# A change to a kernel

A Trainium2 kernel in raw Bass. Each change is traced through the code before it is run; then its result is given, and at the end why.

## The inputs

From the reference program:

~~~python
D_MODEL = 1024
BATCH = 1
SEQ = 256
DEPTH = 1
N_HEADS = 8
HEAD_DIM = 64
N_KV = 2
GQA = N_HEADS // N_KV
CMP_BLOCK = 32
CMP_STRIDE = 16
SLC_BLOCK = 64
N_SLC = 16
WINDOW = 512
Q_BLOCK = 128
SLC_Q_BLOCK = 64
FORCE_SCORE = 1e4
SCALE = 1.0 / math.sqrt(HEAD_DIM)
CONV_WIDTH = D_MODEL
CONV_K = 3
D_FF = 4 * D_MODEL
EPS = 1e-6
NEG_INF = -1e30
QW = N_HEADS * HEAD_DIM
KVW = N_KV * HEAD_DIM
SPLITS = (QW, KVW, KVW, KVW, KVW, KVW, KVW, 3 * N_HEADS,
          CONV_WIDTH, CONV_WIDTH, CONV_WIDTH, D_MODEL, D_MODEL)
PROJ_WIDTH = sum(SPLITS)
SPLIT_POINTS = tuple(int(v) for v in np.cumsum(SPLITS)[:-1])
N_MEM = 256
CONV_CH = D_MODEL
CONV_WIDTH_2 = 31
HEAD_DIM_2 = D_MODEL // N_HEADS
ATTN_W = N_HEADS * HEAD_DIM_2
IDX_HEADS = 8
IDX_DIM = 64
TOPK_MAX = 256
X_HEADS = 4
X_HEAD_DIM = 128
X_W = X_HEADS * X_HEAD_DIM
D_FF_2 = 4 * D_MODEL
IN_SIZES = (CONV_CH, CONV_CH, ATTN_W, ATTN_W, ATTN_W, IDX_HEADS * IDX_DIM, IDX_DIM, IDX_HEADS, D_MODEL, D_MODEL)
def setup_inputs(seed=0):
    out = dict(first_inputs(seed))
    for name, value in second_inputs(seed + 1).items():
        if name != "x":
            out[name + "_2"] = value
    return out
def setup_inputs(seed=0):
    import zlib
    import numpy as np
    out = dict(_drawn_inputs(seed))
    spreads = {}
    factors = {'q_norm_g': 3.203,
     'k_norm_g': 3.974,
     'cmp_pos_k': 8.0,
     'norm_mix_g_2': 5.628,
     'b_gate_2': 8.0,
     'conv_b_2': 6.58,
     'conv_ln_g_2': 8.0,
     'conv_ln_b_2': 8.0,
     'norm_x_g_2': 8.0,
     'norm_mem_g_2': 8.0,
     'norm_ffn_g_2': 11.317,
     'norm_final_g_2': 8.061}
    for name, (base, spread) in spreads.items():
        noise = np.random.default_rng([zlib.crc32(name.encode()), seed]).standard_normal(out[name].shape)
        drawn = base * np.exp(spread * noise) if base else spread * noise
        out[name] = __import__('jax').numpy.asarray(drawn.astype(out[name].dtype))
    for name, factor in factors.items():
        out[name] = (out[name] * factor).astype(out[name].dtype)
    return out
~~~

## The kernel

This version passes the check below. Parts that the changes do not touch are left out, as marked.

~~~python
import itertools
from contextlib import ExitStack
import numpy as np
import concourse.bass as bass
from concourse import mybir
F32 = mybir.dt.float32
F32R = mybir.dt.float32r
ALU = mybir.AluOpType
ACT = mybir.ActivationFunctionType
AX = mybir.AxisListType
P = 128
D = 1024
# ... lines 13 to 28 left out
N_X, N_MEM, N_2, N_MIX, N_XA, N_FFN, N_END = range(7)
T_X, T_M1, T_MEM, T_2, T_MIX, T_M2, T_XA, T_FFN = range(8)
POW = {n: i for i, n in enumerate((N_X, N_MEM, N_MIX, N_XA, N_END))}
END_PARTS = (((1, 1, 0, 512), (1, 2, 512, 1024)), ((0, 1, 0, 320), (1, 3, 640, 1024), (0, 2, 320, 640)))
TURN = {s: i for i, s in enumerate((T_M1, T_2, T_MIX, T_M2, T_XA, T_FFN))}
GAIN = {T_X: "norm1", T_MEM: "normmem", T_2: "norm2", T_MIX: "normmix", T_XA: "normx", T_FFN: "normffn"}
PE_CONV = 5
HALVES = ("b1_c0", "mk", "b2_cg0", "b2_ca0")
def build(nc, A, out):
    ctx = ExitStack()
    with ctx:
        def sb(name, cols, dt=F32):
            return ctx.enter_context(nc.sbuf_tensor(name, [P, cols], dt))
        def sem(name):
            return ctx.enter_context(nc.semaphore(name))
# ... lines 44 to 46 left out
        XT = sb("XT", 8 * 512, F32R)
        ZO = sb("ZO", 16 * 512, F32R)
        ZT, OT = ZO[:, 0:8 * 512], ZO[:, 8 * 512:16 * 512]
        X = sb("X", 2 * D)
# ... lines 51 to 54 left out
        PB = [ctx.enter_context(nc.psum_tensor(f"pb{i}", [P, 512], F32)) for i in range(8)]
# ... lines 56 to 65 left out
        KXT = work(0, "KXT", 1024)[:, :].rearrange("p (h n) -> p h n", h=4)
# ... lines 67 to 112 left out
        QX = work(W0, "QX", 1024)[:, :].rearrange("p (h n) -> p h n", h=4)
        S5 = work(W0 + 1024, "S5", 2048)[:, :].rearrange("p (i n) -> p i n", i=4)
        P5 = work(W0 + 6144, "P5", 2048)[:, :].rearrange("p (i n) -> p i n", i=4)
# ... lines 116 to 124 left out
        st_end = [0]
        def st(n):
            st_end[0] += n
            assert st_end[0] <= 800
            return ST[:, st_end[0] - n:st_end[0]]
        NS = [{(t, i): st(1) for t in range(2) for i in range(2)} for _ in range(7)]
# ... lines 131 to 137 stand in the diff
        ggv = GG.rearrange("p (t b h) -> p t b h", t=2, b=3)
        CM, CSUM, CRI, CGI = st(16), st(16), st(16), st(16)
        KSS, KSA, KRS = st(1)[0:30, :], st(1)[0:30, :], st(1)[0:30, :]
        IM, INM, ISM, IRI, IGI = ([st(2) for _ in range(4)] for _ in range(5))
        M8 = [[st(8), st(8)] for _ in range(2)]
        WI = st(16)
        units = []
        first, count, kind = {}, {}, {}
        order = []
        def group(name, how, w, n0, n=512, kts=8, kt0=0):
            first[name], count[name], kind[name] = len(units), kts // 2, how
            order.append(name)
            for k in range(0, kts, 2):
                a = w[(kt0 + k) * P:(kt0 + k + 2) * P, n0:n0 + n].rearrange("(k p) n -> p k n", p=P)
                units.append(([(a, 0, n)], 2, n))
        w_in, w_in2 = A["w_in"], A["w_in_2"]
        group("b1_q", "rows", w_in, 0)
        group("b1_kv", "rows", w_in, 512)
# ... lines 156 to 176 left out
        group("mv", "rows", A["wx_kv_2"], 512)
        def conv_groups(i):
            group(f"b2_cg{i}", "cols", w_in2, 1024 + 512 * i)
            group(f"b2_ca{i}", "cols", w_in2, 512 * i)
        conv_groups(0)
        group("b2_qi", "cols", w_in2, 5120)
        ki = w_in2[:, 5632:5696].rearrange("(k p) n -> p k n", p=P)
        wi = w_in2[:, 5696:5704].rearrange("(k p) n -> p k n", p=P)
        first["b2_ki"], count["b2_ki"], kind["b2_ki"] = len(units), 1, "one"
        order.append("b2_ki")
        units.append(([(ki, 0, 64), (wi, 64, 8)], 8, 72))
        conv_groups(1)
        for nm, o in (("k", 3072), ("q", 2048)):
            for i in range(2):
                group(f"b2_{nm}{i}", "cols", w_in2, o + 512 * i)
        for nm, o in (("v", 4096), ("gc", 5704), ("ga", 6728)):
            for i in range(2):
                group(f"b2_{nm}{i}", "rows", w_in2, o + 512 * i)
# ... lines 195 to 205 stand in the diff
        NU = len(units)
        raw_in = [sem(f"raw_landed{i}") for i in range(NRAW)]
        landed, n_raw = [], [0] * NRAW
        for u, (parts, _, _) in enumerate(units):
            n_raw[u % NRAW] += 16 * len(parts)
            landed.append(n_raw[u % NRAW])
        hi, lo = sem("w_hi_made"), sem("w_lo_made")
        unit_done, tile_done = sem("unit_done"), sem("tile_done")
        out_a, out_d = sem("tile_out_act"), sem("tile_out_dve")
        by_act = {"b1_q", "b1_kv", "b1_w", "b1_c1", "b1_gb0", "b1_gb1", "b1_ga0", "b1_ga1", "mv", "b2_cg1", "b2_qi", "b2_ki", "b2_k0", "b2_k1", "b2_q0", "b2_q1", "b2_v0", "b2_v1"}
        tile_at, out_at, bank_of, bank_free = {}, {}, {}, {}
        n_tile, n_out, begin, left = 0, {"a": 0, "d": 0}, 0, [None] * 4
        for name in order:
            end = (unit_done, first[name] + count[name])
            n = {"rows": 2, "cols": 4, "one": 1, "down": 2 if "_dn7" in name else 0}[kind[name]]
# ... lines 221 to 232 stand in the diff
                    bank_of[name, t] = 4 + 2 * int(name[-1]) + t
                    continue
                b = (begin + t) % 4
                bank_of[name, t], bank_free[name, t], left[b] = b, left[b], out_at[name, t]
            begin += n if kind[name] in ("rows", "one") else 0
        x_in, mem_in = [sem("x_landed0"), sem("x_landed1")], [sem("mem_landed0"), sem("mem_landed1")]
        xt_in = [sem(f"x_columns_landed{i}") for i in range(4)]
        mt_in, kx_scaled = sem("mem_columns_landed"), sem("cross_keys_scaled")
        dr_made, rx_done, rx_out = sem("factor_diagonals"), sem("factor_rows"), sem("factor_rows_copied")
        cst_in, prm_in, cb_in, wc_in = sem("consts_landed"), sem("params_landed"), sem("consts2_landed"), sem("wcmp_landed")
        left_out, halves_in, gs_made = sem("left_halves_copied"), sem("halves_multiplied"), sem("conv_gates_made")
        zeros = sem("zeros_made")
        first_in, first_k = [sem(f"first_k_tile_landed{u}") for u in range(3)], [sem(f"first_k_tile_made{u}") for u in range(3)]
        bg_in, gf_in, stored = sem("gate_bias_landed"), sem("final_gain_landed"), sem("stored")
        end_tile, end_x, end_g, end_upper = sem("end_tile"), sem("end_x"), sem("end_gained"), sem("end_upper_columns_added")
# ... lines 248 to 253 stand in the diff
        for s in range(8):
            for j in range(4):
                t_at[s, j] = t_at.get((s, j - 1) if j else (s - 1, 3), 0) + (2 if s in GAIN else 1)
        def t_ready(s):
            def ready(kt):
                if s in GAIN:
                    return t_lo, t_at[s, kt // 2] - 1 + kt % 2
                return t_lo, t_at[s, kt // 2]
            return ready
        dve_step, act_step = sem("dve_step"), sem("act_step")
        q_sq, q_mean, q_rs, q_scaled, g_exp, g_made = (sem(x) for x in (
            "q_squares", "q_mean", "q_factor", "q_scaled", "gate_exp", "gate_made"))
        qk_t, qk_out, k_twice = sem("qk_turned"), sem("qk_copied"), sem("keys_twice")
        kcv_out, kct_zero, kp_made, comp, kc_out, kc_mean, kc_rs, kc_scaled, kc_t, kct_out = (sem(x) for x in (
            "kcv_copied", "kct_zeroed", "kp_made", "compressed", "kc_copied", "kc_mean", "kc_factor", "kc_scaled", "kc_turned", "kct_copied"))
        cs_done, cs_sub, cs_exp, cs_p, pc_t, pc_out = (sem(x) for x in (
            "cmp_scores", "cmp_less_max", "cmp_exp", "cmp_p", "cmp_p_turned", "cmp_p_copied"))
        sc_done, sc_max, sc_exp, sc_ri, sc_p, pt_done, pt_out, pv_done = (sem(x) for x in (
            "scores", "scores_max", "scores_exp", "scores_factor", "scores_p", "p_turned", "p_copied", "pv_summed"))
        sc_biased = sem("scores_biased")
        pair_done, o_hi, o_lo = sem("pair_summed"), sem("o_hi_made"), sem("o_lo_made")
        z_hi, z_lo = sem("z_hi_made"), sem("z_lo_made")
        gate, mixed = sem("gates_made"), sem("mixed")
        right, h_sq, h_hi, h_lo = sem("right_half_copied"), sem("h_squared"), sem("h_hi_made"), sem("h_lo_made")
        ix_done, ix_relu, ix_sum, sel_made = sem("index_scores"), sem("index_relu"), sem("index_summed"), sem("selection")
        wi_t, wi_out, ki_moved = sem("wi_turned"), sem("wi_copied"), sem("ki_moved")
        wq_made, u4_zero, cv_done, y_made, cv_out = (sem(x) for x in (
            "conv_blocks_made", "u4_zeroed", "conv_tile_done", "y_made", "conv_copied"))
        u4_in = sem("u4_landed")
        ln_tiles, ln_sum, ln_mu, ln_sub, ln_sq, ln_sqs, ln_var, ln_sd, ln_norm, silu_done = (sem(x) for x in (
            "ln_tiles_summed", "ln_summed", "ln_mean", "ln_less_mean", "ln_square", "ln_squares_summed", "ln_var", "ln_sd",
            "ln_normed", "silu_done"))
        xs_done, xs_neg, xs_exp, xs_p, xp_t, xp_out, xv_done = (sem(x) for x in (
# ... lines 287 to 298 left out
        def sync_program(e):
            xv = A["x"].rearrange("o (t p) d -> p (o t) d", p=P)
            memv = A["mem_2"].rearrange("o (t p) d -> p (o t) d", p=P)
            def load(u):
                parts, nk, n = units[u]
                view = raw[u % NRAW][:, 0:nk * n].rearrange("p (k n) -> p k n", k=nk)
                for src, c0, w in parts:
                    e.dma_start(view[:, :, c0:c0 + w], src).then_inc(raw_in[u % NRAW], 16)
            def load_columns(i):
                a, b = ((0, 264), (264, 520), (520, 1032), (1032, 2056))[i]
                e.dma_start(XG[:, a:b], A[f"xt{i}"]).then_inc(xt_in[i], 16)
            def load_k(u, k):
                e.dma_start(raw[u][:, 512 * k:512 * k + 512], A["w_first"][2 * u + k]).then_inc(raw_in[u] if k else first_in[u], 16)
# ... lines 312 to 323 left out
            for u in range(NRAW, NU):
                if u in (6, 7):
                    t = u - 6
                    e.dma_start(X[:, t * D:t * D + D], xv[:, t, :]).then_inc(x_in[t], 16)
                if u == 8:
                    e.dma_start(CST[:, :], A["consts"]).then_inc(cst_in, 16)
                if u == 9:
                    e.dma_start(PR[:, 8:NPRM], A["params"][:, 8:NPRM]).then_inc(prm_in, 16)
                if u == 13:
                    e.dma_start(WC, A["wcmp"].rearrange("p (w j e) -> p w j e", w=2, j=16)).then_inc(wc_in, 16)
                if u == 16:
                    e.dma_start(CB[:, :], A["consts2"]).then_inc(cb_in, 16)
                if u == b1 + 46:
                    e.wait_ge(pv_done, 16)
                    e.dma_start(MT[:, :], A["memt"]).then_inc(mt_in, 16)
# ... lines 339 to 354 left out
                if u == f2 + 24:
                    e.wait_ge(xv_done, 4)
                    e.dma_start(GF[:, :], A["norm_final_g_2"].broadcast_to([P, D])).then_inc(gf_in, 16)
# ... lines 358 to 366 left out
        def tensor_program(e):
            def mm(o, l, r, start, stop):
                return e.matmul(o, l, r, start=start, stop=stop, skip_group_check=True)
            def turn(o, s):
                n = s.shape[0]
                return e.transpose(o, s, ident[0:n, 0:n])
            def weights(u):
                e.wait_ge(lo, u + 1)
                return weight_tiles(u)
            def weight_tiles(u):
                _, nk, n = units[u]
                return (whi[u % NW][:, 0:nk * n].rearrange("p (k n) -> p k n", k=nk),
                        wlo[u % NW][:, 0:nk * n].rearrange("p (k n) -> p k n", k=nk))
            def wait_bank(name, t):
                if bank_free[name, t]:
                    e.wait_ge(*bank_free[name, t])
            def first_rows(name, T):
                for u in range(count[name] - 1):
                    h, l = weight_tiles(u)
                    for k in range(2):
                        kt = 2 * u + k
                        e.wait_ge(*((hi, u + 1) if k else (first_k[u], 1)))
                        for part in range(2):
                            e.wait_ge((t_hi, t_lo)[part], kt + 1)
# ... lines 391 to 399 left out
                    i.then_inc(unit_done, 1)
            def rows(name, T, ready, *sides, begin=0):
                last = count[name] - 1
                for q in range(begin, count[name]):
# ... lines 404 to 406 left out
                    for t, k in ([(t, k) for t in range(2) for k in range(2)] if q == last else
# ... lines 408 to 418 left out
                        if k == 1 and t == 1:
                            i.then_inc(unit_done, 1)
                        elif q == last and k == 1:
                            i.then_inc(tile_done, 1)
                    for s in sides:
                        next(s, None)
            def cols_pair(name, T, ready, *sides):
                last = count[name] - 1
                for q in range(count[name]):
# ... lines 428 to 445 left out
                    for f in range(4):
                        if by_tile:
                            long_products(f)
                        for k in range(2):
                            kt = 2 * q + k
                            i = mm(PB[bank_of[name, f]][:, 0:256], l[:, k, f * P:f * P + P],
                                   T[:, kt * 512:kt * 512 + 256], False, q == last and k == 1)
                        if f == 3:
                            i.then_inc(unit_done, 1)
                        elif q == last:
                            i.then_inc(tile_done, 1)
                    for s in sides:
# ... lines 458 to 464 stand in the diff
                        o = PB[bank_of[name, f]][:, 0:256]
                        if q == 0:
                            wait_bank(name, f)
                        for k in range(2):
                            kt = 2 * q + k
                            if f == 0:
                                e.wait_ge(*ready(kt))
                            a = kt * 512
                            mm(o, h[:, k, f * P:f * P + P], T[:, a:a + 256], kt == 0, False)
                            mm(o, h[:, k, f * P:f * P + P], T[:, a + 256:a + 512], False, False)
                            i = mm(o, l[:, k, f * P:f * P + P], T[:, a:a + 256], False, q == last and k == 1)
                        if f == 3:
                            i.then_inc(unit_done, 1)
                        elif q == last:
                            i.then_inc(tile_done, 1)
                    for s in sides:
                        next(s, None)
            def turn_tiles(s, j, src, free=None):
                if free:
                    e.wait_ge(*free)
                for k in range(2):
                    for t in range(2):
                        c = t * D + (2 * j + k) * P
                        i = turn(PB[4 + j][:, k * 256 + t * P:k * 256 + t * P + P], src[:, c:c + P])
                i.then_inc(turned, 1)
            def now(steps):
                for _ in steps:
# ... lines 492 to 497 left out
                e.wait_ge(cst_in, 16)
                e.wait_ge(dr_made, 2)
                mm(PB[4][:, 0:256], ones, DR[:, :], True, True).then_inc(rx_done, 1)
                yield
            def turn_block1():
                yield
                for j in range(2):
                    e.wait_ge(mixed, 2)
                    turn_tiles(T_M1, j, GB)
                    yield
                yield
                for j in range(2, 4):
                    e.wait_ge(mixed, 4)
                    turn_tiles(T_M1, j, GB)
                yield
                e.wait_ge(t_lo, t_at[T_M1, 0])
                e.wait_ge(dr_made, 4)
                mm(PB[4][:, 0:256], ones, DR[:, :], True, True).then_inc(rx_done, 1)
                for _ in range(4):
                    yield
                e.wait_ge(rx_out, 2)
                for j in range(2):
                    e.wait_ge(*out_at["b1_wo0", 1])
                    turn_tiles(T_2, j, X, (t_lo, t_at[T_M1, j]))
                    yield
                yield
                for j in range(2, 4):
                    e.wait_ge(*out_at["b1_wo1", 1])
                    turn_tiles(T_2, j, X, (t_lo, t_at[T_M1, j]))
                yield
            def turn_mix():
                for _ in range(3):
                    yield
                for j in range(4):
                    rows_scaled(j)
                    turn_tiles(T_MIX, j, XS, out_at[f"f1_dn7_{j // 2}", j % 2])
                yield
            def turn_block2():
                yield
                for j in range(2):
                    e.wait_ge(mixed, 6)
                    turn_tiles(T_M2, j, GC2, (ln_var, 1))
                    yield
                yield
                for j in range(2, 4):
                    e.wait_ge(mixed, 8)
                    turn_tiles(T_M2, j, GC2)
                for _ in range(5):
                    yield
                for j in range(2):
                    e.wait_ge(*out_at["b2_wm0", 1])
                    turn_tiles(T_XA, j, X, (t_lo, t_at[T_M2, j]))
                    yield
                yield
                for j in range(2, 4):
                    e.wait_ge(*out_at["b2_wm1", 1])
                    turn_tiles(T_XA, j, X, (t_lo, t_at[T_M2, j]))
                yield
            def turn_ffn():
                for j in range(2):
                    e.wait_ge(*out_at["xo0", 1])
                    turn_tiles(T_FFN, j, X, (o_lo, 12 + j + 1))
                yield
                yield
                for j in range(2, 4):
                    e.wait_ge(*out_at["xo1", 1])
                    turn_tiles(T_FFN, j, X, (o_lo, 12 + j + 1))
                yield
            def attention1():
                for s in range(STEPS1):
# ... lines 568 to 586 left out
                    if s == 6:
                        e.wait_ge(kc_scaled, 1)
                        e.wait_ge(kcv_out, 4)
                        turn(PB[7][:, 0:30], KCN[0:30, :]).then_inc(kc_t, 1)
# ... lines 591 to 802 left out
            i.then_inc(unit_done, 1)
            side, taps = attention2(), conv_taps()
            for name in ("b2_cg1", "b2_ca1", "b2_k0", "b2_k1", "b2_q0", "b2_q1"):
                cols(name, XT, ready, side, taps)
# ... lines 807 to 812 left out
            now(side)
            for i in range(2):
                rows(f"b2_wa{i}", OT, lambda kt: (o_lo, 4 + kt + 1), norm)
            now(norm)
            rows("b2_wc0", ZT, lambda kt: (z_lo, 8 + kt + 1))
            side = turn_block2()
# ... lines 819 to 825 stand in the diff
                e.wait_ge(*out_at["xq", h])
                e.wait_ge(kx_scaled, 4)
                for t in range(2):
                    i = mm(o[:, 256 * t:256 * t + 256], QX[:, h, t * P:t * P + P], KXT[:, h, :], t == 0, t == 1)
                i.then_inc(xs_done, 1)
            def cross_turn(h):
# ... lines 832 to 838 stand in the diff
                e.wait_ge(xp_out, h + 1)
# ... lines 840 to 871 stand in the diff
            side = turn_ffn()
            rows("xo1", OT, lambda kt: (o_lo, 12 + kt + 1), side)
            ffn("f2", T_FFN, side)
        def scalar_program(e):
            n_act = [0]
            def step(i):
                i.then_inc(act_step, 1)
                n_act[0] += 1
            def copy(o, i, scale=1.0):
                return e.activation(o, i, ACT.Copy, scale=scale)
            made = [0]
            def make_hi():
                u = made[0]
                if u == NU:
                    return
                made[0] += 1
                _, nk, n = units[u]
                c = nk * n
                e.wait_ge(raw_in[u % NRAW], landed[u])
                if u >= NW:
                    e.wait_ge(unit_done, u - NW + 1)
                copy(whi[u % NW][:, 0:c], raw[u % NRAW][:, 0:c]).then_inc(hi, 1)
            owed = [0]
# ... lines 895 to 907 left out
            def copy_col(name, f, dst):
                e.wait_ge(*tile_at[name, f])
                copy(dst, PB[bank_of[name, f]][:, 0:256]).then_inc(out_a, 1)
# ... lines 911 to 913 left out
            def copy_left(name, f, dst):
                e.wait_ge(*tile_at[name, f])
                copy(dst, PB[bank_of[name, f]][:, 0:256]).then_inc(left_out, 1)
            def copy_out(name, t, dst, scale=1.0):
                e.wait_ge(*tile_at[name, t])
                copy(dst, PB[bank_of[name, t]][:, 0:units[first[name]][2]], scale).then_inc(out_a, 1)
            def norm_square(n, src, i, t, dump=None):
                a = t * D + 512 * i
                e.activation(in_xs(i, t) if dump is None else dump, src[:, a:a + 512], ACT.Square,
                             accum_out=NS[n][t, i]).then_inc(squares, 1)
            def in_xs(i, t):
                return XS[:, t * D + 512 * i:t * D + 512 * i + 512]
            def make_t_hi(s, j, T):
# ... lines 927 to 932 left out
                else:
                    d = T[:, 2 * j * 512:(2 * j + 2) * 512].rearrange("p (k h n) -> p k h n", k=2, h=2)
                    copy(d[:, :, 0, :], PB[4 + j][:, :].rearrange("p (k n) -> p k n", k=2)).then_inc(t_hi, 1)
# ... lines 936 to 1019 left out
            def head_squares(n):
                c0, nh, a = ((0, 8, 0), (768, 2, 1024), (1024, 2, 1280))[n]
# ... lines 1022 to 1024 left out
            def attention1():
                e.activation(GE.rearrange("p (t n) -> p t n", t=2), QKV[:, :, 1280:1304], ACT.Exp,
                             scale=-1.0).then_inc(g_exp, 1)
# ... lines 1028 to 1066 left out
            def exps(j, base):
                post = 2.0 ** -(head_of(j)[0] + 1) if base == 0 else 1.0
                e.wait_ge(sc_max, base + j + 1)
                for t, (c0, c1) in enumerate(SEG):
                    i = e.activation(SM[j % 4][:, c0:c1], SM[j % 4][:, c0:c1], ACT.Exp, bias=INM[j % 4][:, t:t + 1],
                                     scale=post, accum_out=ISM[j % 4][:, t:t + 1])
# ... lines 1073 to 1122 left out
            def attention2():
                for s in range(46):
# ... lines 1125 to 1127 left out
                    if s % 2 == 0 and 2 <= s < 10:
                        for h in (s - 2, s - 1):
# ... lines 1130 to 1132 left out
                            e.activation(SM[h % 4][:, :], PB[4 + h % 2][:, 0:384], ACT.Relu,
                                         scale=0.125).then_inc(ix_relu, 1)
# ... lines 1135 to 1144 left out
            def conv_outs():
                for _ in range(16):
                    yield
                for n in range(8 - PE_CONV):
                    e.wait_ge(cv_done, n + 1)
                    e.activation(YC[:, PE_CONV + n, :], PB[6 + n % 2][:, 0:256], ACT.Identity,
                                 bias=prm("convb2", PE_CONV + n)).then_inc(cv_out, 1)
                    yield
                    yield
            def conv_norm():
# ... lines 1155 to 1168 left out
                for f in range(8):
                    e.activation(YC[:, f, :], YC[:, f, :], ACT.Silu, scale=prm("lng", f),
                                 bias=prm("lnb", f)).then_inc(silu_done, 1)
# ... lines 1172 to 1188 left out
            for j in range(4):
                for k in range(2):
# ... lines 1191 to 1196 left out
                    if j < 3:
                        e.wait_ge(raw_in[j] if k else first_in[j], 16)
                        copy(whi[j][:, 512 * k:512 * k + 512], raw[j][:, 512 * k:512 * k + 512]).then_inc(
# ... lines 1200 to 1202 left out
            for n, (name, c0, w) in enumerate((("b1_q", 0, 512), ("b1_kv", 512, 512), ("b1_w", 1024, 280))):
# ... lines 1204 to 1212 left out
                for t in range(2):
                    e.wait_ge(factor, t + 1)
# ... lines 1215 to 1230 left out
            for nm, G in (("ga", GA), ("gb", GB)):
                for i in range(2):
# ... lines 1233 to 1235 left out
                    for t in range(2):
                        g = G[:, t * D + 512 * i:t * D + 512 * i + 512]
                        if nm == "gb" and i:
                            e.wait_ge(*tile_at["b1_gb1", t])
                            e.activation(g, PB[bank_of["b1_gb1", t]][:, :], ACT.Sigmoid, scale=NR[N_X][t]).then_inc(out_a, 1)
# ... lines 1241 to 1265 left out
            for t in range(2):
                e.wait_ge(factor, 2 * POW[N_MEM] + t + 1)
# ... lines 1268 to 1278 left out
            copy(KW[0:72, :], PB[bank_of["b2_ki", 0]][0:72, 0:256]).then_inc(out_a, 1)
# ... lines 1280 to 1300 left out
            run("b2_wa0", norm)
            sigmoid(GC2, lambda t: out_at["b2_gc1", t])
            sigmoid(GA2, lambda t: out_at["b2_ga1", t])
            run("b2_wa1", norm)
            run("b2_wc0", norm)
            now(norm)
# ... lines 1307 to 1320 stand in the diff
                for t in range(2):
                    i = e.activation(S5[:, h, 256 * t:256 * t + 256], PB[4 + h][:, 256 * t:256 * t + 256], ACT.Exp,
                                     bias=INM[h][:, t:t + 1], scale=XR[:, t:t + 1], accum_out=ISM[h][:, t:t + 1])
# ... lines 1324 to 1340 stand in the diff
            e.activation(DG[0:1, 256:257], DG[0:1, 257:258], ACT.Sqrt)
            ffn("f2", side)
            def end_square(n, t, a, b, acc):
                e.wait_ge(end_x, n)
                e.activation(MSQ[:, a:b], X[:, t * D + a:t * D + b], ACT.Square, accum_out=acc).then_inc(end_sq, 1)
            def end_factor_root(t, last):
                e.wait_ge(end_sum, t + 1)
                e.activation(NMEAN[N_END][t], last, ACT.Sqrt, bias=NSUM[N_END][t]).then_inc(end_root, 1)
            def end_scale(t):
                e.wait_ge(end_g, t + 1)
                e.wait_ge(factor, 2 * POW[N_END] + t + 1)
                for i, n, a, b in END_PARTS[t]:
                    if i == 1:
                        copy(XS[:, t * D + a:t * D + b], XS[:, t * D + a:t * D + b], NR[N_END][t]).then_inc(end_out[1], 1)
                if t == 1:
                    _, n, a, b = END_PARTS[1][1]
# ... lines 1357 to 1368 left out
        def vector_program(e):
            n_dve = [0]
            def step(i):
                i.then_inc(dve_step, 1)
                n_dve[0] += 1
            def after_step():
                e.wait_ge(dve_step, n_dve[0])
            made = [0]
            def make_lo():
                u = made[0]
                if u == NU:
                    return
                made[0] += 1
                _, nk, n = units[u]
                c = nk * n
                e.wait_ge(hi, u + 1)
                e.tensor_tensor(wlo[u % NW][:, 0:c], raw[u % NRAW][:, 0:c], whi[u % NW][:, 0:c].bitcast(F32),
                                ALU.subtract).then_inc(lo, 1)
            owed = [0]
# ... lines 1388 to 1408 left out
            def mean(n, t, sums):
                e.wait_ge(squares, sums)
                step(e.tensor_tensor(NSUM[n][t], NS[n][t, 0], NS[n][t, 1], ALU.add))
                after_step()
                e.tensor_scalar(NMEAN[n][t], NSUM[n][t], 1.0 / D, EPS, ALU.mult, ALU.add).then_inc(summed, 1)
            def norm_rows(n, src, dst):
                for t in range(2):
                    mean(n, t, 4 * n + 3 + t)
                for i in range(2):
                    for t in range(2):
                        if i == 0:
                            e.wait_ge(factor, 2 * POW[n] + t + 1)
                        c = slice(t * D + 512 * i, t * D + 512 * i + 512)
                        e.tensor_scalar(dst[:, c], src[:, c], NR[n][t], None, ALU.mult).then_inc(scaled, 1)
# ... lines 1423 to 1431 left out
            def make_t_lo(s, j, T):
                e.wait_ge(t_hi, t_at[s, j])
                if s in GAIN:
                    for k in range(2):
                        a = (2 * j + k) * 512
                        e.scalar_tensor_tensor(
                            out=T[:, a + 256:a + 512], in0=PB[4 + j][:, k * 256:k * 256 + 256],
                            scalar=prm(GAIN[s], 2 * j + k), in1=T[:, a:a + 256].bitcast(F32), op0=ALU.mult,
                            op1=ALU.subtract).then_inc(t_lo, 1)
                else:
                    d = T[:, 2 * j * 512:(2 * j + 2) * 512].rearrange("p (k h n) -> p k h n", k=2, h=2)
                    e.tensor_tensor(d[:, :, 1, :], PB[4 + j][:, :].rearrange("p (k n) -> p k n", k=2),
                                    d[:, :, 0, :].bitcast(F32), ALU.subtract).then_inc(t_lo, 1)
            def turn_block1():
                for t in range(2):
                    e.wait_ge(factor, 2 * POW[N_MEM] + t + 1)
                    e.tensor_scalar(DR[:, t * P:t * P + P], ident, NR[N_MEM][t], None, ALU.mult).then_inc(dr_made, 1)
# ... lines 1449 to 1459 left out
                for j in range(4):
                    for kt in (2 * j, 2 * j + 1):
                        a = kt * 512
                        e.wait_ge(t_hi, t_at[T_MEM, j] - 1 + kt % 2)
                        e.scalar_tensor_tensor(out=OT[:, a + 256:a + 512], in0=MT[:, kt * 256:kt * 256 + 256],
                                               scalar=prm(GAIN[T_MEM], kt), in1=OT[:, a:a + 256].bitcast(F32),
                                               op0=ALU.mult, op1=ALU.subtract).then_inc(t_lo, 1)
# ... lines 1467 to 1474 left out
            def turn_block2():
# ... lines 1476 to 1481 left out
                for j in range(2, 4):
                    make_t_lo(T_M2, j, XT)
                for _ in range(5):
                    yield
                for j in range(2):
# ... lines 1487 to 1502 stand in the diff
                yield
                for j in range(2):
                    make_t_lo(T_FFN, j, XT)
                yield
                yield
# ... lines 1508 to 1510 left out
            def biased(j, base):
# ... lines 1512 to 1524 left out
                e.tensor_scalar(INM[b], IM[b], -post, None, ALU.mult).then_inc(sc_max, 1)
            def factors(j, base):
                b = j % 4
                e.wait_ge(sc_exp, base + j + 1)
                if base:
                    e.reciprocal(IRI[b], ISM[b]).then_inc(sc_ri, 1)
                else:
                    step(e.reciprocal(IRI[b], ISM[b]))
                    after_step()
                    e.tensor_tensor(IGI[b], IRI[b], ggv[:, :, 1 + head_of(j)[1], head_of(j)[0]], ALU.mult).then_inc(sc_ri, 1)
# ... lines 1535 to 1545 left out
            def head_scale(n):
                c0, nh = ((0, 8), (768, 2), (1024, 2))[n]
# ... lines 1548 to 1558 left out
            def attention1():
# ... lines 1560 to 1562 left out
                e.reciprocal(GG, GE).then_inc(g_made, 1)
# ... lines 1564 to 2002 left out
            def cross_query(f):
                e.wait_ge(*tile_at["xq", f])
                e.tensor_copy(QX[:, f, :], PB[bank_of["xq", f]][:, 0:256]).then_inc(out_d, 1)
            def cross_max(h):
                e.wait_ge(xs_done, h + 1)
                step(e.tensor_reduce(IM[h], PB[4 + h][:, :].rearrange("p (t n) -> p t n", t=2), AX.X, ALU.max))
                after_step()
                e.scalar_tensor_tensor(out=INM[h], in0=IM[h], scalar=-1.0, in1=XR, op0=ALU.mult,
                                       op1=ALU.mult).then_inc(xs_neg, 1)
            def cross_scale(h):
                e.wait_ge(xs_exp, h + 1)
                step(e.reciprocal(IRI[h], ISM[h]))
                after_step()
                for t in range(2):
# ... lines 2017 to 2042 stand in the diff
            run("xo1", side)
            add_x("xo1", 1)
            ffn("f2", side)
            e.wait_ge(unit_done, first["f2_dn6_1"] + 2)
            e.scalar_tensor_tensor(out=X[:, D + 768:2 * D], in0=PB[7][:, 256:512], scalar=NR[N_FFN][1],
                                   in1=X[:, D + 768:2 * D], op0=ALU.mult, op1=ALU.add).then_inc(end_upper, 1)
            e.wait_ge(gf_in, 16)
            def end_add(n, t, a, b, bank):
                c = slice(t * D + a, t * D + b)
                e.wait_ge(end_tile, n)
                e.scalar_tensor_tensor(out=X[:, c], in0=PB[bank][:, a % 512:(b - 1) % 512 + 1],
                                       scalar=NR[N_FFN][t], in1=X[:, c], op0=ALU.mult, op1=ALU.add).then_inc(end_x, 1)
            def end_gain(n, t, a, b):
                c = slice(t * D + a, t * D + b)
                e.wait_ge(end_x, n)
                return e.scalar_tensor_tensor(out=XS[:, c], in0=X[:, c], scalar=float(D) ** 0.5, in1=GF[:, a:b],
# ... lines 2059 to 2067 left out
            def end_factor(t):
                e.wait_ge(end_root, t + 1)
                e.reciprocal(NR[N_END][t], NMEAN[N_END][t]).then_inc(factor, 1)
# ... lines 2071 to 2084 left out
            e.scalar_tensor_tensor(out=MSQ[:, 768:1024], in0=X[:, D + 768:2 * D], scalar=1.0, in1=X[:, D + 768:2 * D],
                                   op0=ALU.mult, op1=ALU.mult, accum_out=NLAST).then_inc(end_sq, 1)
# ... lines 2087 to 2089 left out
            e.wait_ge(factor, 2 * POW[N_END] + 2)
            for i, n, a, b in END_PARTS[1]:
                if i == 0:
                    h = XS[:, D + a:D + b]
                    e.tensor_scalar(h, h, NR[N_END][1], None, ALU.mult).then_inc(end_out[0], 1)
        def pool_program(e):
# ... lines 2096 to 2098 left out
            def norm(n):
                for t in range(2):
                    e.wait_ge(summed, 2 * POW[n] + t + 1)
                    power(NR[n][t], NMEAN[n][t], P, 1).then_inc(factor, 1)
# ... lines 2103 to 2118 left out
        def _(e):
            sync_program(e)
        @block.tensor
        def _(e):
            tensor_program(e)
        @block.scalar
        def _(e):
            scalar_program(e)
        @block.vector
        def _(e):
            vector_program(e)
        @block.gpsimd
        def _(e):
# ... lines 2132 to 2139 left out
    for c0, t, n in ((0, 0, 128), (128, 1, 256)):
# ... lines 2141 to 2154 left out
def kernel(**inputs):
    import concourse.bacc as bacc
    from concourse.bass_utils import run_bass_kernel_spmd
    I = {k: np.asarray(v) for k, v in inputs.items()}
# ... lines 2159 to 2190 left out
    A = {k: nc.dram_tensor(f"in_{k}", v.shape, mybir.dt.from_np(v.dtype), kind="ExternalInput").ap()
# ... lines 2192 to 2196 left out
~~~

## The check

Each version is built for the chip and then run in the instruction-level simulator with its race detector on. The run must end, and the outputs must be finite and agree with the reference within bounds. A version can fail by a data race, a semaphore race, a deadlock, NaN or inf, wrong values, a read of memory that it has not written, or a refusal by the build. The simulator fills memory that was never written with NaN and refuses most reads of bytes that still belong to an earlier tile. The race detector takes semaphore waits and drains, with what follows from them, as order. Queue order serves between TensorE's matmuls and transposes, except in the row-tile case below; on another engine it does not order a compute instruction's write after an earlier compute instruction's read, whatever the distance. It also counts as data races, when nothing orders them, two engines on one PSUM bank and 32-partition quadrant, reads included; two matmuls from different row tiles of one tiling mode into one bank and quadrant; and two Pool instructions in which different Q7 cores both read or both write the same 16 partitions, the cores being counted from each operand's start partition. A wait on an engine's compute instruction covers its earlier compute instructions. Most reads of SBUF or PSUM bytes last written under another tensor's name are refused, padding included.

## Change 1, to the kernel above

~~~diff
--- before.py
+++ after.py
@@ -131,7 +131,8 @@
         NLAST = st(1)
         NSUM = [[st(1) for t in range(2)] for _ in range(7)]
         NMEAN = [[st(1) for t in range(2)] for _ in range(7)]
-        NR = [[st(1) for t in range(2)] for _ in range(7)]
+        NR2 = [st(2) for _ in range(7)]
+        NR = [[v[:, t:t + 1] for t in range(2)] for v in NR2]
         SS, SA, RS = ([st(16), st(4), st(4)] for _ in range(3))
         XR = st(2)
         GG, GE = st(48), st(48)
@@ -195,11 +196,11 @@
         for nm, w in (("wa", A["w_attn_out_2"]), ("wc", A["w_conv_out_2"]), ("wm", A["w_mix_out_2"])):
             for i in range(2):
                 group(f"b2_{nm}{i}", "rows", w, 512 * i)
-        group("xq", "cols", A["wx_q_2"], 0, kts=4)
-        count["xq"] = 4
-        for i in range(2):
-            a = A["wx_q_2"][4 * P:8 * P, 256 * i:256 * i + 256].rearrange("(k p) n -> p k n", p=P)
-            units.append(([(a, 0, 256)], 4, 256))
+        first["xq"], count["xq"], kind["xq"] = len(units), 4, "cols"
+        order.append("xq")
+        for h, n, kt0, kts in ((0, 2, 0, 4), (2, 1, 0, 8), (0, 2, 4, 4), (3, 1, 0, 8)):
+            a = A["wx_q_2"][kt0 * P:(kt0 + kts) * P, h * P:(h + n) * P].rearrange("(k p) n -> p k n", p=P)
+            units.append(([(a, 0, n * P)], kts, n * P))
         for i in range(2):
             group(f"xo{i}", "rows", A["wx_o_2"], 512 * i, kts=4)
         ffn_groups("f2", A["w_ff1_2"], A["w_ff2_2"])
@@ -221,12 +222,12 @@
             for t in range(n):
                 if t == n - 1:
                     tile_at[name, t] = end
-                elif name == "xq" and t == 1:
+                elif name == "xq" and t == 2:
                     tile_at[name, t] = (unit_done, first[name] + 3)
                 else:
                     n_tile += 1
                     tile_at[name, t] = (tile_done, n_tile)
-                by = "a" if name in by_act or name == "xq" and t % 2 == 0 else "d"
+                by = "a" if name in by_act or name == "xq" and t == 0 else "d"
                 n_out[by] += 1
                 out_at[name, t] = (out_a if by == "a" else out_d, n_out[by])
                 if kind[name] == "down":
@@ -248,6 +249,7 @@
         end_sq, end_sum, end_root = sem("end_squares"), sem("end_others_summed"), sem("end_root")
         end_out = [sem("end_left"), sem("end_right")]
         xr_made = sem("cross_scale_made")
+        last_done, last_neg, last_exp, last_p = (sem(x) for x in ("last_scores", "last_max", "last_exps", "last_ps"))
         squares, summed, factor, scaled = sem("squares_summed"), sem("mean_made"), sem("factor_made"), sem("rows_scaled")
         turned, t_hi, t_lo = sem("turned"), sem("turned_hi"), sem("turned_lo")
         t_at = {}
@@ -458,7 +460,7 @@
                         next(s, None)
             def cols(name, T, ready, *sides):
                 last = count[name] - 1
-                for q in range(count[name] if name != "xq" else 2):
+                for q in range(count[name]):
                     u = first[name] + q
                     h, l = weights(u)
                     for f in range(4):
@@ -819,7 +821,18 @@
             rows("b2_wc1", ZT, lambda kt: (z_lo, 8 + kt + 1), side)
             for i in range(2):
                 rows(f"b2_wm{i}", XT, t_ready(T_M2), side)
-            cols("xq", XT, t_ready(T_XA), side)
+            def cross_query(h, u, k0, c0, kts, end=None):
+                hi_w, lo_w = weights(first["xq"] + u)
+                o, c = PB[bank_of["xq", h]][:, 0:256], slice(c0, c0 + P)
+                for k, kt in enumerate(kts):
+                    if kt == 0:
+                        wait_bank("xq", h)
+                    e.wait_ge(*t_ready(T_XA)(kt))
+                    mm(o, hi_w[:, k0 + k, c], XT[:, kt * 512:kt * 512 + 256], kt == 0, False)
+                    mm(o, hi_w[:, k0 + k, c], XT[:, kt * 512 + 256:kt * 512 + 512], False, False)
+                    i = mm(o, lo_w[:, k0 + k, c], XT[:, kt * 512:kt * 512 + 256], False, kt == 7)
+                if end:
+                    i.then_inc(*end)
             def cross_scores(h):
                 o = PB[4 + h]
                 e.wait_ge(t_lo, t_at[T_XA, h])
@@ -832,7 +845,7 @@
                 e.wait_ge(xs_p, h + 1)
                 for k in range(2):
                     for t in range(2):
-                        i = turn(PB[h][:, 256 * k + P * t:256 * k + P * t + P],
+                        i = turn(PB[bank_of["xq", h]][:, 256 * k + P * t:256 * k + P * t + P],
                                  S5[:, h, 256 * t + P * k:256 * t + P * k + P])
                 i.then_inc(xp_t, 1)
             def cross_values(h):
@@ -840,32 +853,40 @@
                 for k in range(2):
                     i = mm(PB[4 + h][:, 0:256], VX[:, k, h * P:h * P + P], P5[:, h, 256 * k:256 * k + 256], k == 0, k == 1)
                 i.then_inc(xv_done, 1)
-            for h in range(4):
-                if h % 2 == 0:
-                    hi_w, lo_w = weights(first["xq"] + 2 + h // 2)
-                o = PB[bank_of["xq", h]][:, 0:256]
-                for k in range(4):
-                    kt, c = 4 + k, slice(P * (h % 2), P * (h % 2) + P)
-                    if h == 0:
-                        e.wait_ge(*t_ready(T_XA)(kt))
-                    mm(o, hi_w[:, k, c], XT[:, kt * 512:kt * 512 + 256], False, False)
-                    mm(o, hi_w[:, k, c], XT[:, kt * 512 + 256:kt * 512 + 512], False, False)
-                    i = mm(o, lo_w[:, k, c], XT[:, kt * 512:kt * 512 + 256], False, k == 3)
-                if h % 2:
-                    i.then_inc(unit_done, 1)
-                    next(side, None)
-                else:
-                    i.then_inc(tile_done, 1)
-                if h in (1, 2):
-                    cross_scores(h - 1)
+            def last_scores():
+                for t in range(2):
+                    if t == 0:
+                        e.wait_ge(t_lo, t_at[T_XA, 3])
+                    e.wait_ge(*out_at["xq", 3])
+                    o = PB[bank_of["xq", 3] if t else 7][:, 0:256]
+                    mm(o, QX[:, 3, t * P:t * P + P], KXT[:, 3, :], True, True).then_inc(last_done, 1)
+            def last_turn():
+                for t in range(2):
+                    e.wait_ge(last_p, t + 1)
+                    for k in range(2):
+                        i = turn(PB[bank_of["xq", 3]][:, 256 * k + P * t:256 * k + P * t + P],
+                                 S5[:, 3, 256 * t + P * k:256 * t + P * k + P])
+                i.then_inc(xp_t, 1)
+            low, high = range(4), range(4, 8)
+            cross_query(0, 0, 0, 0, low)
+            next(side, None)
+            cross_query(1, 0, 0, P, low, (unit_done, 1))
+            cross_query(2, 1, 0, 0, low)
+            cross_query(0, 2, 0, 0, high, (tile_done, 1))
+            cross_query(1, 2, 0, P, high, (tile_done, 1))
+            cross_scores(0)
+            cross_query(2, 1, 4, 0, high, (unit_done, 2))
+            cross_scores(1)
+            cross_query(3, 3, 0, 0, low)
             cross_scores(2)
-            cross_scores(3)
+            cross_query(3, 3, 4, 0, high, (unit_done, 1))
             cross_turn(0)
             cross_turn(1)
+            last_scores()
             cross_values(0)
             cross_turn(2)
             cross_values(1)
-            cross_turn(3)
+            last_turn()
             cross_values(2)
             cross_values(3)
             rows("xo0", OT, lambda kt: (o_lo, 12 + kt + 1))
@@ -1307,14 +1328,13 @@
             side = turn_block2()
             for name in ("b2_wc1", "b2_wm0", "b2_wm1"):
                 run(name, side)
-            for q in range(4):
+            for q in range(3):
                 if owed[0]:
                     owed[0] = 0
                     make_hi()
                 next(side, None)
-                if q < 3:
+                if q < 2:
                     make_hi()
-            owed[0] = 1
             copy_col("xq", 0, QX[:, 0, :])
             def cross_exp(h):
                 e.wait_ge(xs_neg, h + 1)
@@ -1324,17 +1344,22 @@
                 i.then_inc(xs_exp, 1)
             def cross_copy(h):
                 e.wait_ge(xp_t, h + 1)
-                copy(P5[:, h, :], PB[h][:, :]).then_inc(xp_out, 1)
-            cross_exp(0)
-            copy_col("xq", 2, QX[:, 2, :])
-            cross_exp(1)
-            cross_exp(2)
+                copy(P5[:, h, :], PB[bank_of["xq", h]][:, :]).then_inc(xp_out, 1)
+            for h in range(3):
+                cross_exp(h)
             cross_copy(0)
-            cross_exp(3)
-            for h in range(1, 4):
-                cross_copy(h)
+            cross_copy(1)
+            for t in range(2):
+                e.wait_ge(last_neg, t + 1)
+                e.activation(S5[:, 3, 256 * t:256 * t + 256], PB[bank_of["xq", 3] if t else 7][:, 0:256], ACT.Exp,
+                             bias=INM[3][:, t:t + 1], scale=XR[:, t:t + 1], accum_out=ISM[3][:, t:t + 1]).then_inc(last_exp, 1)
+            cross_copy(2)
             for h in range(4):
+                if h == 1:
+                    cross_copy(3)
                 make_o_hi(h, 4 + h, (xv_done, h + 1))
+            make_hi()
+            owed[0] = 1
             run("xo0")
             side = turn_ffn()
             run("xo1", side)
@@ -1487,16 +1512,13 @@
                     make_t_lo(T_XA, j, XT)
                     yield
                 yield
+                for t in range(2):
+                    mean(N_XA, t, 4 * N_XA + 3 + t)
                 for j in range(2, 4):
                     make_t_lo(T_XA, j, XT)
                 yield
-                for t in range(2):
-                    mean(N_XA, t, 4 * N_XA + 3 + t)
-                yield
-                for t in range(2):
-                    e.wait_ge(factor, 2 * POW[N_XA] + t + 1)
-                    i = e.tensor_scalar(XR[:, t:t + 1], NR[N_XA][t], 128.0 ** -0.5, None, ALU.mult)
-                i.then_inc(xr_made, 1)
+                e.wait_ge(factor, 2 * POW[N_XA] + 2)
+                e.tensor_scalar(XR, NR2[N_XA], 128.0 ** -0.5, None, ALU.mult).then_inc(xr_made, 1)
                 e.wait_ge(xr_made, 1)
                 yield
             def turn_ffn():
@@ -2017,26 +2039,38 @@
                     s = S5[:, h, 256 * t:256 * t + 256]
                     i = e.tensor_scalar(s, s, IRI[h][:, t:t + 1], None, ALU.mult)
                 i.then_inc(xs_p, 1)
-            for q in range(4):
+            for q in range(3):
                 if owed[0]:
                     owed[0] = 0
                     make_lo()
                 next(side, None)
-                if q < 3:
+                if q < 2:
                     make_lo()
-            owed[0] = 1
             cross_query(1)
             cross_max(0)
+            cross_query(2)
             cross_max(1)
             cross_scale(0)
-            cross_query(3)
             cross_max(2)
             cross_scale(1)
-            cross_max(3)
+            cross_query(3)
             cross_scale(2)
-            cross_scale(3)
+            for t in range(2):
+                e.wait_ge(last_done, t + 1)
+                step(e.tensor_reduce(IM[3][:, t:t + 1], PB[bank_of["xq", 3] if t else 7][:, 0:256], AX.X, ALU.max))
+                after_step()
+                e.scalar_tensor_tensor(out=INM[3][:, t:t + 1], in0=IM[3][:, t:t + 1], scalar=-1.0, in1=XR[:, t:t + 1],
+                                       op0=ALU.mult, op1=ALU.mult).then_inc(last_neg, 1)
+            for t in range(2):
+                e.wait_ge(last_exp, t + 1)
+                step(e.reciprocal(IRI[3][:, t:t + 1], ISM[3][:, t:t + 1]))
+                after_step()
+                v = S5[:, 3, 256 * t:256 * t + 256]
+                e.tensor_scalar(v, v, IRI[3][:, t:t + 1], None, ALU.mult).then_inc(last_p, 1)
             for h in range(4):
                 make_o_lo(h, 12 + h, 4 + h)
+            make_lo()
+            owed[0] = 1
             run("xo0")
             add_x("xo0", 0)
             side = turn_ffn()
~~~

### Trace

1. Hunks in order.
- `NR2` gives each norm one two-column slice of ST, and `NR` becomes views of it.
- The xq units stay four, but are cut differently. u0 is heads 0-1 with tiles 0-3, u1 is head 2 with all 8, u2 is heads 0-1 with tiles 4-7, u3 is head 3 with all 8.
- `tile_at["xq", 2]` becomes the `unit_done` entry. Only t=0 is copied by the scalar engine.
- Four semaphores are added: `last_done`, `last_neg`, `last_exp`, `last_p`.
- `cols` loses its xq case.
- On PE, `cross_query`, `last_scores` and `last_turn` replace the old loop. They touch the xq banks, PB[7], QX and S5.
- ACT and DVE each make any owed unit and two more in the loop, and one later. They copy the queries in a new order and treat head 3 in two halves, through PB[7] and head 3's xq bank.
- The `N_XA` mean moves before the last two `make_t_lo`, and XR is written by one instruction.

2. NR2. Seven slices of 2 columns equal fourteen of 1, so ST use does not grow. The XR write reads `NR2[N_XA]`, and Pool writes both columns as `NR[n][t]` views of the same tensor. The wait `factor >= 2 * POW[N_XA] + 2` covers both, and `xr_made` is still waited on afterwards. Closed.

3. Unit shapes. u0 is 4 x 256 = 1024 columns, u1 is 8 x 128 = 1024, u2 is 1024 and u3 is 1024, the size of an ordinary unit. Each has one DMA part. In `cross_query(2, 1, 4, 0, high, ...)`, k0=4 gives slots 4..7 for tiles 4..7, the right rows. In `cross_query(1, 2, 0, P, high, ...)`, columns 128..255 of u2 are head 1. The products match the old sum.

4. Completion counts, with F = `first["xq"]`. Head 1 low brings `unit_done` to F+1. Heads 0 and 1 high raise `tile_done` twice, matching t=0 and t=1. Head 2 high adds 2 and gives F+3, the value `tile_at` asks. Head 3 gives F+4. u2 is last read by head 1 high, before head 2 high on the same queue, so F+3 truthfully covers u1 and u2. The step of 2 is unusual: the overview of the Trainium skill lists compute semaphores as incrementing by 1. No printed line of the builder refuses it, so some doubt stays.

5. Do the weight makers stall? ACT makes any owed unit, then two, then copies head 0. PE issues `cross_scores(0)`, which waits for that copy, before head 2 high brings F+3. Up to that point `unit_done` stays at F+1. If ACT's second make waited for F+2, the engines would lock. `make_hi` waits for `u - NW + 1`, so the answer hangs on the lookahead at entry. That depends on `run` and the prologue, which are left out. The printed lines do not decide it.

6. Query order. DVE raises `out_d` for heads 1, 2, 3 in that order, as `out_at` counts. `cross_query(2)` on DVE waits F+3. PE reaches F+3 after `cross_scores(0)`, which needs only ACT's copy. `cross_scores(1)` needs DVE's head 1 copy, already made before `cross_max(0)`. Head 3's copy comes after `cross_scale(1)`, which needs `xs_exp` 2. PE has issued scores 0..2 by then. No cycle among these.

7. PB[7]. Its earlier content is the T_XA turn for j=3, and `last_scores` waits `t_lo >= t_at[T_XA, 3]`. DVE reads it for the maximum, ACT for exp. `cross_values(3)` rewrites it only after `xp_out` 4, which follows both. Closed by that wait.

8. Head 3's xq bank, called B3. PE writes the query there, DVE copies it out, and `last_scores` waits `out_at["xq", 3]`. With t=1, `o = PB[bank_of["xq", 3] if t else 7][:, 0:256]` puts the second row tile's scores in B3 columns 0..255. Two readers follow: DVE's maximum for t=1 and ACT's exp for t=1. Is each finished before `last_turn` writes B3?

9. `last_turn` at t=0 runs `e.wait_ge(last_p, 1)`, then transposes into B3 columns 0..127 and 256..383. The first `last_p` increment comes from DVE's second loop at t=0. DVE has by then issued both maxima, and the t=1 maximum precedes it on DVE, so that reader is covered.

10. For ACT, the DVE loop at t=0 has waited only `last_exp >= 1`. That increment is made by the exp on PB[7]. The exp on B3 is ACT's next instruction and raises `last_exp` to 2, for which DVE waits only in trip t=1, after `last_p` is already 1. A wait on an instruction covers earlier ones, not this later one.

11. Could another PE wait cover it? Before `last_turn`, PE waits `xs_p` 3 in `cross_turn(2)` and `xp_out` 2 in `cross_values(1)`. `cross_copy(1)` precedes both exps on ACT. `xp_out` 3 would follow the exps, but its wait is in `cross_values(2)`, after `last_turn`. So nothing orders the exp's read of B3 columns 0..255 before the transpose into columns 0..127. It is an overlap of bytes as well as of bank and quadrant. The PSUM page of the Trainium skill makes a TensorE write with a ScalarE read on one bank and quadrant a collision error.

12. Remaining places. S5's t=0 transpose reads columns 0..255, and exp t=1 writes 256..511, so they are disjoint. Rows xo0 and xo1 reuse the xq banks after `cross_values(3)`, whose `xp_out` 4 covers all four copies. The moved `mean` waits for `squares`; ACT's order there is left out.

13. Weighing. The missing order between ACT's second exp and PE's first head 3 transpose exists on every schedule, since no wait links them. A lock over the unseen lookahead or a refusal of the increment of 2 would be met earlier, but neither is established. The forecast is a data race on the xq bank of head 3.

Verdict before the run: it fails with a data race (chance of passing: 5 in 100).

### Result

The version failed with a data race.

~~~text
PsumBankConflict: PSUM bank conflict (core 0): PE WRITE(pb0) and the earlier Activation READ(pb0) both use PSUM bank 0, partitions 0-31, and nothing orders them: the earlier instruction is Activation instruction #650 and engine PE is only synchronized with Activation instructions through #649.
Prior Instruction I-8694 : ACT Activation wait:S[last_max]>=2 out=[dt.float32@S5_set+1792:[[2048, 128], [1, 256]], dt.float32@ST_set+331:[[800, 128], [1, 1]]] in=[dt.float32@pb0_set:[[512, 128], [1, 256]], dt.float32@ST_set+323:[[800, 128], [1, 1]], dt.float32@ST_set+144:[[800, 128], [1, 1]], 0] func=ActivationFunctionType.Exp  update:S[last_exps]++1
Current Instruction I-5922 :  PE Matmult wait:S[last_ps]>=1 out=[dt.float32@pb0_set:[[512, 128], [1, 128]]] in=[dt.float32@CST_set:[[1057, 128], [1, 128]], dt.float32@S5_set+1536:[[2048, 128], [1, 128]]] start_tensor_calc=True stop_tensor_calc=True is_transpose=True tile_size=(128, 128) tile_position=(0, 0) 
~~~

## Trying a fix

Steps 8 to 11 found this fault. The message's pb0 is B3: Activation #650 is step 10's second exp, and the Matmult behind S[last_ps]>=1 is the first transpose in `last_turn`. PE knows Activation only through #649. It must wait for `last_exp` 2 there, after which both halves are read.

~~~diff
--- before.py
+++ after.py
@@ -862,4 +862,5 @@
                     mm(o, QX[:, 3, t * P:t * P + P], KXT[:, 3, :], True, True).then_inc(last_done, 1)
             def last_turn():
+                e.wait_ge(last_exp, 2)
                 for t in range(2):
                     e.wait_ge(last_p, t + 1)
~~~

The second increment of `last_exp` comes from the exp that reads pb0, so the transposes now follow that read; DVE's maxima are covered by `last_p`. No cycle arises: both exps need only `last_neg`, which needs `last_done`, and PE issues `last_scores` earlier. `last_exp` never exceeds 2. What remains is a hidden fault after this point, in the unit makers or the reuse of banks by xo0, whose printed waits look sufficient. Chance of passing: 88 in 100.

The patched version passed the check.

The run confirms that the added wait orders the read of the bank by ACT's second exp before PE's transposes and that no later fault stops the check; the patched version was not run on a chip. It cures the fault and gives up overlap of the t=0 transposes with that exp. "It must wait" is too strong: DVE could wait `last_exp` 2 before `last_p`. "Need only `last_neg`" omits `cross_copy(1)`'s earlier wait on `xp_t`. For the unit makers the printed waits do not decide, since they also rest on `run` and other left-out lines; there only the run answers.

## Why change 1 failed

The rule, from the check and the PSUM page of the Trainium skill, is that two engines on one bank and quadrant need an order. Before the change, both halves of head 3's scores lay in PB[7], its transposes wrote another bank, and `xs_exp` rose only at the second exp.

A chip would be exposed too: such a collision returns wrong read data. Whether the two overlap in time on a chip is not run.

The trace in hindsight. The forecast was right, and steps 9 to 11 decided it and hold. Step 6's "needs only ACT's copy" is not exact: `cross_scores(0)` also waits for `t_lo` and for `kx_scaled` 4. Step 5 rested on left-out lines, the lookahead of `run`. The runs answer both doubts for the build and simulator: the failing version was built with the `unit_done` increment of 2 from step 4, and PE reached `last_turn`, which it issues after that increment and after `cross_scores(0)`. The patched version then ran to the end, so neither was refused or locked; a chip's view of the increment is not run.

To carry over. When a tile is split in halves with a semaphore step per half, check that the wait before rewriting a bank and quadrant covers the reader of whichever half lies there, on each engine that reads it, not just the half whose data is consumed.
